# A change to a kernel

A Trainium2 kernel in raw Bass. Each change is traced through the code before it is run; then its result is given, and at the end why.

## The inputs

From the reference program:

~~~python
D_MODEL = 1024
BATCH = 1
SEQ = 256
DEPTH = 1
CHUNK = 64
N_MEM = 256
BRANCH_WIDTH = 512
N_BRANCH = 3
HEAD_DIM = 64
FOX_HEADS = BRANCH_WIDTH // HEAD_DIM
CONV_K = 3
CONV_GROUPS = 8
XA_HEADS = 4
XA_HEAD_DIM = BRANCH_WIDTH // XA_HEADS
Q_BLOCK = 128
N_EXPERTS = 32
TOP_K = 4
D_FF = D_MODEL
SWIGLU_ALPHA = 1.702
SWIGLU_LIMIT = 7.0
NORM_EPS = 1e-5
QK_EPS = 1e-6
PROJ_SPLITS = (BRANCH_WIDTH, BRANCH_WIDTH, BRANCH_WIDTH, FOX_HEADS,
               BRANCH_WIDTH, BRANCH_WIDTH, BRANCH_WIDTH, BRANCH_WIDTH, N_BRANCH * D_MODEL)
PROJ_COLS = 7 * BRANCH_WIDTH + FOX_HEADS + N_BRANCH * D_MODEL
kernel_name = 'hybrid_fox_shortconv_memxattn_moe'
_drawn_inputs = setup_inputs
def setup_inputs(seed: int = 0) -> dict:
    key = jax.random.key(seed)
    ks = jax.random.split(key, 24)
    L = DEPTH
    f32 = jnp.float32
    def nrm(k, shape, scale):
        return jax.random.normal(k, shape, f32) * scale
    return {
        'x': nrm(ks[0], (BATCH, SEQ, D_MODEL), 1.0),
        'mem': nrm(ks[1], (BATCH, N_MEM, D_MODEL), 1.0),
        'norm1_g': 1.0 + nrm(ks[2], (L, D_MODEL), 0.02),
        'w_in': nrm(ks[3], (L, D_MODEL, PROJ_COLS), D_MODEL ** -0.5),
        'b_forget': 3.0 + nrm(ks[4], (L, FOX_HEADS), 0.5),
        'b_gate': nrm(ks[5], (L, N_BRANCH, D_MODEL), 0.1),
        'fox_q_g': 1.0 + nrm(ks[6], (L, HEAD_DIM), 0.02),
        'fox_k_g': 1.0 + nrm(ks[7], (L, HEAD_DIM), 0.02),
        'conv_w': nrm(ks[8], (L, CONV_K, BRANCH_WIDTH), CONV_K ** -0.5),
        'mem_norm_g': 1.0 + nrm(ks[9], (L, D_MODEL), 0.02),
        'w_mem_kv': nrm(ks[10], (L, D_MODEL, 2 * BRANCH_WIDTH), D_MODEL ** -0.5),
        'xa_q_g': 1.0 + nrm(ks[11], (L, XA_HEAD_DIM), 0.02),
        'xa_k_g': 1.0 + nrm(ks[12], (L, XA_HEAD_DIM), 0.02),
        'w_branch': nrm(ks[13], (L, N_BRANCH, BRANCH_WIDTH, D_MODEL), BRANCH_WIDTH ** -0.5),
        'w_out': nrm(ks[14], (L, D_MODEL, D_MODEL), D_MODEL ** -0.5),
        'norm2_g': 1.0 + nrm(ks[15], (L, D_MODEL), 0.02),
        'w_router': nrm(ks[16], (L, D_MODEL, N_EXPERTS), D_MODEL ** -0.5),
        'b_router': nrm(ks[17], (L, N_EXPERTS), 0.01),
        'w_up': nrm(ks[18], (L, N_EXPERTS, D_MODEL, 2 * D_FF), D_MODEL ** -0.5),
        'b_up': nrm(ks[19], (L, N_EXPERTS, 2 * D_FF), 0.01),
        'w_down': nrm(ks[20], (L, N_EXPERTS, D_FF, D_MODEL), D_FF ** -0.5),
        'b_down': nrm(ks[21], (L, N_EXPERTS, D_MODEL), 0.01),
    }
def setup_inputs(seed=0):
    import zlib
    import numpy as np
    out = dict(_drawn_inputs(seed))
    spreads = {}
    factors = {'fox_q_g': 3.649,
     'fox_k_g': 14.236,
     'mem_norm_g': 4.431,
     'xa_q_g': 6.778,
     'xa_k_g': 5.674,
     'b_router': 9.037,
     'b_up': 24.32,
     'b_down': 28.024,
     'norm2_g': 3.4}
    for name, (base, spread) in spreads.items():
        noise = np.random.default_rng([zlib.crc32(name.encode()), seed]).standard_normal(out[name].shape)
        drawn = base * np.exp(spread * noise) if base else spread * noise
        out[name] = __import__('jax').numpy.asarray(drawn.astype(out[name].dtype))
    for name, factor in factors.items():
        out[name] = (out[name] * factor).astype(out[name].dtype)
    return out
~~~

## The kernel

This version passes the check below. Parts that the changes do not touch are left out, as marked.

~~~python
from contextlib import ExitStack
import concourse.bass as bass
from concourse import mybir
F32 = mybir.dt.float32
F32R = mybir.dt.float32r
BF16 = mybir.dt.bfloat16
I32 = mybir.dt.int32
U32 = mybir.dt.uint32
ALU = mybir.AluOpType
ACT = mybir.ActivationFunctionType
AX = mybir.AxisListType.X
P = 128
SEQ = 256
NT = SEQ // P
D = 1024
# ... lines 16 to 18 left out
FOX_H, FOX_D = 8, 64
MEM_H, MEM_D = 4, 128
NEXP, TOPK, FF = 32, 4, 1024
NORM_EPS, QK_EPS = 1e-5, 1e-6
ALPHA, LIMIT = 1.702, 7.0
SLOTS = 64
EXTRA = (SEQ * TOPK - 1) // SLOTS
EXTRA_COLS = EXTRA + 1
TABLE = NEXP + EXTRA_COLS + 4
NEG = -1.0e30
C_G1, C_GM, C_G2, C_CONV = 0, 8, 16, 24
C_XQ, C_XK, C_FQ, C_FK = 36, 37, 38, 39
NCOLS = 40
R_NEG, R_POS, R_END = 64, 96, 104
# ... lines 33 to 67 left out
JOBS = auxiliary_jobs()
JOB = {(kind, arg): n for n, (_, kind, arg) in enumerate(JOBS)}
SPLIT_JOBS = [n for n, (_, kind, _) in enumerate(JOBS) if kind in ("hT", "mT", "fox_y", "mem_y", "zT")]
# ... lines 71 to 76 stand in the diff
        self.nc, self.at, self.end = nc, start, end
    def place(self, name, shape, dt):
# ... lines 79 to 85 left out
def jobs_at(step):
    return [(n, kind, arg) for n, (s, kind, arg) in enumerate(JOBS) if s == step]
def hybrid_block(nc, x_d, mem_d, w_in, w_kv, w_branch, w_out, w_up, w_down,
                 cols_d, spread_d, wf_d, wr_d, b_gate, b_up, b_down, out):
    ctx = ExitStack()
    with ctx:
        def sb(name, shape, dt, where=None):
            return (where or always).place(name, shape, dt)
        def sem(name):
            return ctx.enter_context(nc.semaphore(name))
        base, top = -(-nc.sbuf_base // 32) * 32, nc.sbuf_base + nc.sbuf_bytes_remaining
# ... lines 97 to 99 left out
        ident = sb("ident", [P, P], F32)
        x1 = sb("x1", [P, NT, D], F32)
        cols = sb("cols", [P, NCOLS], F32)
        qcols = sb("qcols", [P, 2], F32)
        spread = sb("spread", [P, 40], F32)
        iota = sb("iota", [P, SLOTS], F32)
# ... lines 106 to 111 left out
        ident_rep = sb("ident_rep", [96, NEXP], BF16)
        tri_strict = sb("tri_strict", [P, P], BF16)
        block_tri = sb("block_tri", [96, 96], BF16)
        ones_bf = sb("ones_bf", [P, P], BF16)
        ones_f = sb("ones_f", [32, P], F32)
        iota_e = sb("iota_e", [32, 2], F32)
# ... lines 118 to 121 left out
        q_rows = sb("q_rows", [P, FOX_H, SEQ], F32, u)
        k_rows = sb("k_rows", [P, FOX_H, SEQ], F32, u)
# ... lines 124 to 150 left out
        yT_lo = [sb("y_fox_lo", [P, KB, SEQ], F32R, r), y_conv_lo, sb("y_mem_lo", [P, KB, SEQ], F32R, r)]
        y = Region(nc, start_y, end_y)
# ... lines 153 to 159 stand in the diff
        wf_hi = sb("wf_hi", [P, KD, FOX_H], F32R, y)
        wf_lo = sb("wf_lo", [P, KD, FOX_H], F32R, y)
        merged = sb("merged", [P, NT, D], F32, r)
# ... lines 163 to 167 left out
        gate_sel = sb("gate_sel", [96, 3, P], BF16, r)
# ... lines 169 to 192 left out
        exp_sel = sb("exp_sel", [96, TABLE], F32, m)
# ... lines 194 to 219 left out
        params_loaded = sem("params_loaded")
# ... lines 221 to 223 left out
        const_built = sem("const_built")
# ... lines 225 to 234 left out
        aux_ready = sem("aux_ready")
        aux_free = [sem(f"aux_free{b}") for b in range(4)]
        part_hi = sem("part_hi")
        squares = sem("squares")
# ... lines 239 to 245 stand in the diff
        conv_y = sem("conv_y")
# ... lines 247 to 321 left out
        def _(sp):
            def load_piece(p):
                if p >= 4:
                    sp.wait_ge(lo_done, 2 * (p - 4) + 2)
                sp.dma_start(raw[:, p % 4], piece_source(p)).then_inc(raw_loaded[p % 4], 16)
            for t in range(NT):
                sp.dma_start(x1[:, t], x_d[t * P:(t + 1) * P, :]).then_inc(x_loaded[t], 16)
            load_piece(0)
            for t in range(NT):
                sp.dma_start(mem_sb[:, t], mem_d[t * P:(t + 1) * P, :]).then_inc(mem_loaded[t], 16)
            for p in range(1, NP):
                load_piece(p)
                if 27 <= p < 27 + KD:
# ... lines 335 to 341 stand in the diff
            for m in range(4):
                sp.dma_start(w_down_ring[:, 2 * m:2 * m + 2],
                             w_down[0, 2 * m * P:(2 * m + 2) * P, :].rearrange("(k p) n -> p k n", p=P)
                             ).then_inc(down_loaded[m], 16)
            def load_item(expert, before):
                for k in range(KD):
                    sp.wait_ge(up_used[k], before)
# ... lines 349 to 351 left out
                for m in range(4):
                    sp.wait_ge(down_used[m] if m < 3 else y_done, before)
# ... lines 354 to 359 left out
            sp.wait_ge(meta_ready, 1)
# ... lines 361 to 366 left out
            for t in range(NT):
                for h in range(2):
                    sp.wait_ge(out_ready, 2 * t + h + 1)
                    sp.dma_start(out[t * P:(t + 1) * P, h * W:(h + 1) * W],
                                 x1[:, t, h * W:(h + 1) * W]).then_inc(stored, 16)
            sp.wait_ge(stored, 16 * 2 * NT)
        @block.gpsimd
        def _(pool):
            steps = [0]
            def chained(ins):
# ... lines 377 to 391 stand in the diff
                                                ALU.mult, ALU.add))
                nc.gpsimd.tensor_tensor(rstd[:, n, 0:count], ms[:, n, 0:count], minus_half[:, 0:count],
# ... lines 394 to 439 stand in the diff
                if n == 4:
                    rstd_of(5, MEM_D, 8, QK_EPS)
# ... lines 442 to 448 left out
                                        ALU.subtract).then_inc(brow_used, 1)
# ... lines 450 to 473 stand in the diff
                pool.wait_ge(parts_pool, t + 1)
            for t in range(NT):
                pool.wait_ge(parts_act, NT + t + 1)
# ... lines 477 to 483 stand in the diff
            act.dma_start(spread[:], spread_d).then_inc(params_loaded, 16)
            act.dma_start(wf[:], wf_d).then_inc(params_loaded, 16)
            def bias_rows(n):
# ... lines 487 to 490 left out
                else:
# ... lines 492 to 499 stand in the diff
                    if s >= 4:
                        act.wait_ge(half_used, s - 3)
                    nc.scalar.activation(w_hi[:, s % 4], raw[:, p % 4, 2 * h:2 * h + 2], ACT.Copy).then_inc(hi_done, 1)
# ... lines 503 to 505 left out
                ins = nc.scalar.activation(xs[:, t], x1[:, t], ACT.Square, accum_out=ss[:, 0, t:t + 1])
# ... lines 507 to 513 stand in the diff
                if kind in ("hT", "mT"):
                    hi, g = (hT_hi, C_G1) if kind == "hT" else (mT_hi, C_GM)
                    act.wait_ge(aux_ready, j + 1)
                    for i in range(2):
                        k = 2 * arg + i
                        ins = nc.scalar.activation(hi[:, k], bank[:, i * SEQ:(i + 1) * SEQ], ACT.Copy,
                                                   scale=cols[:, g + k:g + k + 1])
                    ins.then_inc(part_hi, 1)
# ... lines 522 to 528 stand in the diff
                elif kind in ("mkT", "xqT"):
                    dst, scale = (mkT, cols[:, C_XK:C_XK + 1]) if kind == "mkT" else (xqT, qcols[:, 1:2])
                    act.wait_ge(aux_ready, j + 1)
                    nc.scalar.activation(dst[:, 2 * arg:2 * arg + 2], bank[:, :].rearrange("p (h s) -> p h s", h=2),
                                         ACT.Copy, scale=scale).then_inc(free, 1)
                elif kind == "logit_f":
                    act.wait_ge(forget_neg, 1)
                    nc.scalar.activation(f_tmp[:, 2], f_tmp[:, 1], ACT.Exp).then_inc(act_step, 1)
# ... lines 537 to 544 stand in the diff
                    if n >= 2:
                        old = SMAX[n - 2]
                        act.wait_ge(aux_ready, JOB[old[0] + "_pT", old[1]] + 1)
                    edges = (0, P, 3 * P) if kind == "fox_s" else (0, SEQ, 2 * SEQ)
                    for t in range(NT):
                        c = slice(edges[t], edges[t + 1])
# ... lines 551 to 553 left out
                elif kind in ("fox_pT", "mem_pT"):
# ... lines 555 to 557 left out
                    if n >= 2:
                        old = SMAX[n - 2]
                        act.wait_ge(aux_ready, JOB[old[0] + "_y", old[1]] + 1)
                    nc.scalar.activation(pT[:, n % 2, 0:width], bank[:, 0:width], ACT.Copy).then_inc(free, 1)
                elif kind == "fox_y":
                    act.wait_ge(aux_ready, j + 1)
                    s = slice(64 * (arg % 2), 64 * (arg % 2) + 64)
                    nc.scalar.activation(yT_hi[0][s, arg // 2], bank[s, 0:SEQ], ACT.Copy).then_inc(part_hi, 1)
                elif kind == "mem_y":
                    act.wait_ge(aux_ready, j + 1)
                    nc.scalar.activation(yT_hi[2][:, arg], bank[:, 0:SEQ], ACT.Copy).then_inc(part_hi, 1)
                elif kind == "zT":
                    act.wait_ge(aux_ready, j + 1)
                    nc.scalar.activation(hT_hi[:, 2 * arg:2 * arg + 2], bank[:].rearrange("p (k s) -> p k s", k=2),
                                         ACT.Copy).then_inc(part_hi, 1)
            def finish_block(b):
# ... lines 574 to 595 left out
                elif kind == "cb":
                    act.wait_ge(conv_y, 1)
                    nc.scalar.activation(yT_hi[1][:], conv_out[:], ACT.Copy).then_inc(conv_hi, 1)
                elif kind == "gate":
# ... lines 600 to 603 left out
                    elif g <= 2:
# ... lines 605 to 609 left out
                    ins.then_inc(block_free[n % 2], 1)
# ... lines 611 to 618 stand in the diff
                    ins.then_inc(ss_ready[1], 1)
                    nc.scalar.activation(b_raw[:], ident[0:96, 0:1].to_broadcast([96, W]), ACT.Copy,
                                         scale=0.0).then_inc(act_step, 1)
                if step + 1 < NP:
                    split_hi(step + 1)
                if step > 0:
                    for j, kind, arg in jobs_at(step - 1):
# ... lines 626 to 636 left out
            for g in range(4):
                if g < NT:
                    act.wait_ge(x1s_ready, g + 1)
                    nc.scalar.activation(m_parts[:, 0, g], x1s[:, g], ACT.Copy).then_inc(parts_act, 1)
# ... lines 641 to 646 left out
            for t in range(NT):
                act.wait_ge(parts_pool, t + 1)
                nc.scalar.activation(m_parts[:, 1, t], x1r[:, t], ACT.Copy).then_inc(parts_act, 1)
# ... lines 650 to 653 left out
            nc.scalar.activation(aT[:, 0], ident[:], ACT.Copy).then_inc(aT_ready, 1)
            nc.scalar.activation(y_sb[:, 0:P], ident[:], ACT.Copy).then_inc(y_ready, 1)
            def item(n):
# ... lines 657 to 660 left out
                nc.scalar.activation(pick_wT[:].rearrange("p t s -> p (t s)"), bank_t[:, 0:NT * P],
                                     ACT.Copy).then_inc(pick_wT_ready, 1)
                act.wait_ge(aT_done, n)
                nc.scalar.activation(aT[:].rearrange("p k s -> p (k s)"), bank_t[:], ACT.Copy).then_inc(aT_ready, 1)
                act.wait_ge(y_done, n)
                nc.scalar.activation(y_sb[:], bank_cy[:], ACT.Copy).then_inc(y_ready, 1)
# ... lines 667 to 674 left out
        def _(dve):
            steps = [0]
            def chained(ins):
                steps[0] += 1
                ins.then_inc(dve_step, 1)
# ... lines 680 to 687 stand in the diff
                                            plain_f32(w_hi[:, s % 4]), ALU.subtract).then_inc(lo_done, 1)
            def finish_job(j, kind, arg):
                bank = aux[j % 4]
                free = aux_free[j % 4]
                if kind in ("hT", "mT"):
                    hi, lo, g = (hT_hi, hT_lo, C_G1) if kind == "hT" else (mT_hi, mT_lo, C_GM)
# ... lines 694 to 699 left out
                    ins.then_inc(free, 1)
                elif kind == "logit_f":
                    dve.wait_ge(aux_ready, j + 1)
                    dve.wait_ge(params_loaded, 16 * 3)
                    nc.vector.tensor_tensor(
                        f_tmp[:, 0], bank[:, 0:NT * FOX_H].rearrange("p (t h) -> p t h", t=NT),
                        spread[:, 0:FOX_H].unsqueeze(1).to_broadcast([P, NT, FOX_H]), ALU.add).then_inc(free, 1)
                    dve.wait_ge(free, j // 4 + 1)
# ... lines 708 to 714 stand in the diff
                    nc.vector.scalar_tensor_tensor(f_cols[:, :, R_POS:R_END], f_tmp[:, 0], 0.0, f_tmp[:, 3],
                                                   ALU.min, ALU.subtract).then_inc(dve_step, 1)
                    steps[0] += 1
# ... lines 718 to 723 stand in the diff
                    if n >= 2:
# ... lines 725 to 731 stand in the diff
                        nc.vector.tensor_copy(score[:, n % 2], bank[:]).then_inc(free, 1)
                    dve.wait_ge(free, j // 4 + 1)
# ... lines 734 to 737 left out
                elif kind in ("fox_y", "mem_y"):
# ... lines 739 to 745 left out
                    nc.vector.tensor_tensor(yT_lo[b][part], bank[s, 0:SEQ], plain_f32(yT_hi[b][part]),
                                            ALU.subtract).then_inc(free, 1)
                elif kind == "zT":
                    dve.wait_ge(part_hi, SPLIT_NO[j] + 1)
                    k = slice(2 * arg, 2 * arg + 2)
                    nc.vector.tensor_tensor(hT_lo[:, k], bank[:].rearrange("p (k s) -> p k s", k=2),
                                            plain_f32(hT_hi[:, k]), ALU.subtract).then_inc(free, 1)
# ... lines 753 to 771 left out
            def block_scale(b):
# ... lines 773 to 780 left out
                if n >= 4:
                    dve.wait_ge(aux_ready, JOB[{4: "qT", 5: "kT"}[n], 3] + 1)
# ... lines 783 to 788 left out
            def finish_block(b):
# ... lines 790 to 792 left out
                if kind == "cc":
# ... lines 794 to 804 left out
                    for c in range(KB):
                        tap = cols[:, C_CONV + c:C_CONV + c + 1]
                        nc.vector.tensor_scalar(conv_out[:, c], conv_u[:, c, 0:SEQ], tap, None,
                                                ALU.mult).then_inc(dve_step, 1)
                        steps[0] += 1
                    for j in (1, 2):
                        dve.wait_ge(dve_step, steps[0])
                        for c in range(KB):
                            tap = cols[:, C_CONV + j * KB + c:C_CONV + j * KB + c + 1]
                            nc.vector.scalar_tensor_tensor(conv_out[:, c], conv_u[:, c, j:j + SEQ], tap,
                                                           conv_out[:, c], ALU.mult, ALU.add).then_inc(dve_step, 1)
# ... lines 816 to 844 left out
                elif kind == "out":
                    half = slice(b[1] * W, (b[1] + 1) * W)
# ... lines 847 to 851 left out
            for t in range(NT):
# ... lines 853 to 865 stand in the diff
                    split_lo(step + 1)
# ... lines 867 to 879 left out
                if step == 0:
                    dve.wait_ge(rstd_ready, 2)
                    dve.wait_ge(aux_ready, JOB["hT", 3] + 1)
                    for t in range(NT):
                        nc.vector.tensor_scalar(xs[:, t], mem_sb[:, t], rstd[:, 1, t:t + 1], None,
                                                ALU.mult).then_inc(xs_ready, 1)
            dve.wait_ge(rstd_ready, 7)
            for t in range(NT):
                nc.vector.tensor_scalar(x1s[:, t], x1[:, t], rstd[:, 6, t:t + 1], None, ALU.mult).then_inc(x1s_ready, 1)
# ... lines 889 to 900 left out
            for t in range(NT):
                nc.vector.tensor_scalar(ntop[:, t:t + 1], top_v[:, t, 0:1], -1.0, None, ALU.mult
                                        ).then_inc(top_ready if t == NT - 1 else dve_step, 1)
            steps[0] += 1
            for t in range(NT):
# ... lines 906 to 912 stand in the diff
            chained(nc.vector.tensor_reduce(chosen[:], hot4[:].rearrange("p t k e -> p t e k"), AX, ALU.add))
            nc.vector.tensor_copy(chosen3[:], chosen[:].unsqueeze(2).to_broadcast([P, NT, 3, NEXP])
                                  ).then_inc(chosen_ready, 1)
            dve.wait_ge(soft_ready, 2)
            chained(nc.vector.reciprocal(top_den[:, :, 1:2], top_den[:, :, 0:1]))
# ... lines 918 to 924 stand in the diff
            slots = acc[1][:, 0:NT * NEXP].rearrange("p (t e) -> p t e", t=NT)
            chained(nc.vector.scalar_tensor_tensor(pos_tab[:, :, 0:NEXP], slots, 1.0, chosen[:], ALU.add, ALU.mult))
# ... lines 927 to 938 left out
            def build_bias_sel(col):
                nc.vector.tensor_scalar(bias_sel[:], ones_bf[0:96, 0:SLOTS], exp_sel[:, col], None,
                                        ALU.mult).then_inc(bias_sel_ready, 1)
            def move_gathered():
                nc.vector.tensor_tensor(xgT[:], bank_cy[:].rearrange("p (k s) -> p k s", k=KD),
                                        cols[:, C_G2:C_G2 + KD].unsqueeze(2).to_broadcast([P, KD, SLOTS]),
                                        ALU.mult).then_inc(xg_ready, 1)
# ... lines 946 to 954 left out
            nc.vector.tensor_copy(extra_bf[:], extra[:, 0:1].to_broadcast([96, 2])).then_inc(extra_ready, 1)
# ... lines 956 to 978 left out
            def item(n):
# ... lines 980 to 988 left out
                nc.vector.tensor_tensor(a_tok[:], glin[:], sig[:], ALU.mult).then_inc(a_ready, 1)
# ... lines 990 to 1008 left out
        def _(pe):
            def bank_of(j):
                if j >= 4:
                    pe.wait_ge(aux_free[j % 4], j // 4)
                return aux[j % 4]
            def job_read(kind, arg):
                j = JOB[kind, arg]
                pe.wait_ge(aux_free[j % 4], j // 4 + 1)
            def do_job(j, kind, arg):
# ... lines 1018 to 1024 stand in the diff
                            k = 2 * arg + i
                            ins = nc.tensor.transpose(bank[:, i * SEQ + t * P:i * SEQ + (t + 1) * P],
                                                      xs[:, t, k * P:(k + 1) * P], ident[:])
# ... lines 1028 to 1033 stand in the diff
                            for c, (a, w) in enumerate(((hT_hi, wf_hi), (hT_lo, wf_hi), (hT_hi, wf_lo))):
                                ins = nc.tensor.matmul(bank[:, t * FOX_H:(t + 1) * FOX_H], a[:, k, s], w[:, k],
                                                       start=(k == 0 and c == 0), stop=(k == KD - 1 and c == 2))
                elif kind == "cum":
# ... lines 1038 to 1052 left out
                elif kind in ("mkT", "xqT"):
                    bank = bank_of(j)
                    block_read(pe, (kind[:2],))
                    for i in range(2):
                        h = 2 * arg + i
                        for t in range(NT):
                            ins = nc.tensor.transpose(bank[:, i * SEQ + t * P:i * SEQ + (t + 1) * P],
                                                      tok[:, 0 if kind == "mkT" else 1, t, h * P:(h + 1) * P], ident[:])
                elif kind == "fox_s":
# ... lines 1062 to 1068 stand in the diff
                                     start=True, stop=True)
                    ins = nc.tensor.matmul(bank[:, P:3 * P], q_rows[0:R_END, arg, P:SEQ], k_rows[0:R_END, arg],
                                           start=True, stop=True)
                elif kind == "mem_s":
# ... lines 1073 to 1079 left out
                elif kind in ("fox_pT", "mem_pT"):
# ... lines 1081 to 1083 left out
                    order = [0, 1, 2] if kind == "fox_pT" else [0, 2, 1, 3]
# ... lines 1085 to 1117 left out
            def piece(p):
                b, half = PIECES[p]
                kind = b[0]
                n = BLOCK_NO[b]
                banks = acc[2 * (n % 2):2 * (n % 2) + 2]
# ... lines 1123 to 1130 stand in the diff
                    if b[1] == 0:
                        for h in range(FOX_H):
                            job_read("fox_y", h)
                    elif b[1] == 1:
# ... lines 1135 to 1138 left out
                if kind == "out" and b[1] == 0:
                    job_read("zT", 2 * half)
                    job_read("zT", 2 * half + 1)
                if kind == "proj":
                    a_hi, a_lo = yT_hi[b[1]], yT_lo[b[1]]
                elif kind in ("mk", "mv"):
                    a_hi, a_lo = mT_hi, mT_lo
                else:
# ... lines 1147 to 1153 stand in the diff
                                         start=True, stop=False)
# ... lines 1155 to 1160 stand in the diff
                        closing = last and h == 1 and i == 1
                        wh, wl = w_hi[:, s % 4, i], w_lo[:, s % 4, i]
                        if kind in ("cu", "cc", "cb"):
                            for c in range(KB):
                                dst = banks[c // 2][:, (c % 2) * SEQ:(c % 2 + 1) * SEQ]
                                cs = slice(c * P, (c + 1) * P)
# ... lines 1167 to 1184 left out
            for g in range(4):
                pe.wait_ge(x1s_ready, NT)
                if g == 0:
                    for b in range(4):
                        js = [j for j in range(len(JOBS)) if j % 4 == b]
                        pe.wait_ge(aux_free[b], len(js))
# ... lines 1191 to 1200 left out
            for t in range(NT):
                for k in range(KD):
                    ins = nc.tensor.matmul(acc[0][:, t * NEXP:(t + 1) * NEXP], h2T[:, k, t * P:(t + 1) * P], wr[:, k],
# ... lines 1204 to 1210 stand in the diff
            nc.tensor.matmul(acc[1][:, NEXP:2 * NEXP], tri_strict[:], hot[1], start=False, stop=True)
            for t in range(NT):
                ins = nc.tensor.matmul(acc[1][0:96, 2 * NEXP:2 * NEXP + 2],
                                       chosen3[:, t].rearrange("p a e -> p (a e)"), ones_bf[:, 0:2],
# ... lines 1215 to 1239 left out
            for t in range(NT):
                c = t * EXTRA_COLS
                nc.tensor.matmul(bank_lin[:, c:c + EXTRA_COLS], posT[:, 0, t], hot_x, start=True, stop=False)
                nc.tensor.matmul(bank_lin[:, c:c + EXTRA_COLS], ones_f[:], xt[0:32, 2], start=False, stop=True)
                nc.tensor.matmul(bank_lin[:, SEQ + c:SEQ + c + EXTRA_COLS], posT[:, 1, t], hot_x, start=True, stop=True)
            nc.tensor.matmul(bank_lin[0:1, 128:128 + EXTRA_COLS], iota_e[:, 0:1], hot_x, start=True, stop=True)
            nc.tensor.matmul(bank_lin[0:1, 128 + EXTRA_COLS:128 + EXTRA_COLS + 1], ones_f[:, 0:1],
# ... lines 1247 to 1253 stand in the diff
            def item(n):
# ... lines 1255 to 1315 left out
def kernel(**inputs):
# ... lines 1317 to 1320 left out
    cols = np.zeros((P, NCOLS), np.float32)
# ... lines 1322 to 1344 left out
~~~

## The check

Each version is built for the chip and then run in the instruction-level simulator with its race detector on. The run must end, and the outputs must be finite and agree with the reference within bounds. A version can fail by a data race, a semaphore race, a deadlock, NaN or inf, wrong values, a read of memory that it has not written, or a refusal by the build. The simulator fills memory that was never written with NaN and refuses most reads of bytes that still belong to an earlier tile.

## Change 1, to the kernel above

~~~diff
--- before.py
+++ after.py
@@ -71,6 +71,11 @@
 SPLIT_NO = {n: i for i, n in enumerate(SPLIT_JOBS)}
 SMAX = [("fox", h) for h in range(FOX_H)] + [("mem", h) for h in range(MEM_H)]
 SMAX_NO = {x: n for n, x in enumerate(SMAX)}
+CONSTANTS = ["ident", "q_clear", "k_clear", "k_ones", "f_cols", "fox_gain", "xa_gain", "q_hot", "mask0", "mask1",
+             "gate_sel", "tri_strict", "block_tri0", "block_tri1", "block_tri2", "iota", "iota_e", "ones_f",
+             "tables"]
+def built(name):
+    return CONSTANTS.index(name) + 1
 BYTES = {F32: 4, F32R: 4, BF16: 2, I32: 4, U32: 4}
 class Region:
     def __init__(self, nc, start, end):
@@ -153,7 +158,6 @@
         mask = sb("mask", [P, 3 * P], F32, y)
         tri_ones = sb("tri_ones", [P, SEQ], F32, y)
         head_hot = sb("head_hot", [P, FOX_H], F32, y)
-        cum = sb("cum", [P, SEQ], F32, y)
         f_cols = sb("f_cols", [P, NT, R_END], F32, y)
         f_tmp = sb("f_tmp", [P, 4, NT, FOX_H], F32, y)
         wf = sb("wf", [P, KD, FOX_H], F32, y)
@@ -239,7 +243,7 @@
         forget_neg = sem("forget_neg")
         forget_log = sem("forget_log")
         forget_ready = sem("forget_ready")
-        rows_ready = sem("rows_ready")
+        k_cum_ready = sem("k_cum_ready")
         max_ready = sem("max_ready")
         exp_ready = sem("exp_ready")
         prob_ready = sem("prob_ready")
@@ -335,7 +339,6 @@
                     if p == 27:
                         sp.wait_ge(aux_ready, JOB["mem_y", MEM_H - 1] + 1)
                         block_read(sp, ("cb",))
-                        sp.wait_ge(rows_ready, 1)
                     k = p - 27
                     sp.dma_start(w_up_ring[:, k], w_up[0, k * P:(k + 1) * P, :]).then_inc(up_loaded[k], 16)
             sp.wait_ge(lo_done, 2 * NP)
@@ -377,15 +380,17 @@
                 steps[0] += 1
                 ins.then_inc(pool_step, 1)
                 pool.wait_ge(pool_step, steps[0])
-            consts = [0]
-            def constant(ins):
-                consts[0] += 1
+            order = iter(CONSTANTS)
+            def constant(name, ins):
+                assert next(order) == name
                 ins.then_inc(const_built, 1)
-                pool.wait_ge(const_built, consts[0])
+                pool.wait_ge(const_built, built(name))
             chained(nc.gpsimd.memset(minus_half[:], -0.5))
             chained(nc.gpsimd.memset(ident[:], 0.0))
-            constant(nc.gpsimd.affine_select(out=ident[:], in_=ident[:], compare_op=ALU.not_equal, fill=1.0,
-                                             base=0, pattern=[[-1, P]], channel_multiplier=1))
+            constant("ident", nc.gpsimd.affine_select(out=ident[:], in_=ident[:], compare_op=ALU.not_equal, fill=1.0,
+                                                      base=0, pattern=[[-1, P]], channel_multiplier=1))
+            constant("q_clear", nc.gpsimd.memset(q_rows[64:P], 0.0))
+            constant("k_clear", nc.gpsimd.memset(k_rows[64:P], 0.0))
             def rstd_of(n, width, count, eps):
                 pool.wait_ge(ss_ready[n], 1)
                 chained(nc.gpsimd.tensor_scalar(ms[:, n, 0:count], ss[:, n, 0:count], 1.0 / width, eps,
@@ -394,46 +399,40 @@
                                         ALU.pow).then_inc(rstd_ready, 1)
                 pool.wait_ge(rstd_ready, n + 1)
             rstd_of(0, D, 2, NORM_EPS)
-            rstd_of(1, D, 2, NORM_EPS)
-            chained(nc.gpsimd.memset(tri_ones[:], 1.0))
-            constant(nc.gpsimd.affine_select(out=tri_ones[:], in_=tri_ones[:], compare_op=ALU.is_ge, fill=0.0,
-                                             base=0, pattern=[[1, SEQ]], channel_multiplier=-1))
-            chained(nc.gpsimd.memset(f_cols[:], 0.0))
-            pool.wait_ge(params_loaded, 16 * 3)
-            constant(nc.gpsimd.tensor_scalar(qcols[:, 0:1], cols[:, C_FQ:C_FQ + 1], FOX_D ** -0.5, None, ALU.mult))
-            constant(nc.gpsimd.tensor_scalar(qcols[:, 1:2], cols[:, C_XQ:C_XQ + 1], MEM_D ** -0.5, None, ALU.mult))
-            rstd_of(2, FOX_D, 16, QK_EPS)
-            chained(nc.gpsimd.memset(q_rows[64:P], 0.0))
-            chained(nc.gpsimd.memset(k_rows[64:P], 0.0))
             chained(nc.gpsimd.memset(head_hot[:], 0.0))
-            chained(nc.gpsimd.memset(k_rows[R_POS:R_END], 1.0))
             for row in (R_NEG, R_POS):
                 hot = head_hot[row:row + FOX_H]
                 chained(nc.gpsimd.affine_select(out=hot, in_=hot, compare_op=ALU.not_equal, fill=1.0,
                                                 base=0, pattern=[[-1, FOX_H]], channel_multiplier=1))
-            chained(nc.gpsimd.tensor_copy(q_rows[R_NEG:R_NEG + FOX_H],
-                                          head_hot[R_NEG:R_NEG + FOX_H].unsqueeze(2).to_broadcast([FOX_H, FOX_H, SEQ])))
-            pool.wait_ge(aux_free[JOB["cum", 0] % 4], JOB["cum", 0] // 4 + 1)
-            chained(nc.gpsimd.tensor_tensor(
-                q_rows[R_POS:R_END], cum[R_POS:R_END].unsqueeze(1).to_broadcast([FOX_H, FOX_H, SEQ]),
-                head_hot[R_POS:R_END].unsqueeze(2).to_broadcast([FOX_H, FOX_H, SEQ]), ALU.mult))
-            nc.gpsimd.tensor_copy(k_rows[R_NEG:R_NEG + FOX_H],
-                                  cum[R_NEG:R_NEG + FOX_H].unsqueeze(1).to_broadcast([FOX_H, FOX_H, SEQ])
-                                  ).then_inc(rows_ready, 1)
-            pool.wait_ge(rows_ready, 1)
-            rstd_of(3, FOX_D, 16, QK_EPS)
+            constant("k_ones", nc.gpsimd.memset(k_rows[R_POS:R_END], 1.0))
+            chained(nc.gpsimd.memset(tri_ones[:], 1.0))
+            chained(nc.gpsimd.affine_select(out=tri_ones[:], in_=tri_ones[:], compare_op=ALU.is_ge, fill=0.0,
+                                            base=0, pattern=[[1, SEQ]], channel_multiplier=-1))
+            constant("f_cols", nc.gpsimd.memset(f_cols[:], 0.0))
+            pool.wait_ge(params_loaded, 16 * 3)
+            constant("fox_gain", nc.gpsimd.tensor_scalar(qcols[:, 0:1], cols[:, C_FQ:C_FQ + 1], FOX_D ** -0.5, None,
+                                                         ALU.mult))
+            constant("xa_gain", nc.gpsimd.tensor_scalar(qcols[:, 1:2], cols[:, C_XQ:C_XQ + 1], MEM_D ** -0.5, None,
+                                                        ALU.mult))
+            rstd_of(1, D, 2, NORM_EPS)
+            constant("q_hot", nc.gpsimd.tensor_copy(
+                q_rows[R_NEG:R_NEG + FOX_H],
+                head_hot[R_NEG:R_NEG + FOX_H].unsqueeze(2).to_broadcast([FOX_H, FOX_H, SEQ])))
             chained(nc.gpsimd.memset(mask[:], 0.0))
-            for c in (0, 2 * P):
-                constant(nc.gpsimd.affine_select(out=mask[:, c:c + P], in_=mask[:, c:c + P], compare_op=ALU.is_ge,
-                                                 fill=NEG, base=0, pattern=[[-1, P]], channel_multiplier=1))
-            assert consts[0] == 6
+            for name, c in (("mask0", 0), ("mask1", 2 * P)):
+                constant(name, nc.gpsimd.affine_select(out=mask[:, c:c + P], in_=mask[:, c:c + P],
+                                                       compare_op=ALU.is_ge, fill=NEG, base=0, pattern=[[-1, P]],
+                                                       channel_multiplier=1))
             chained(nc.gpsimd.memset(ones_bf[:], 1.0))
             chained(nc.gpsimd.memset(ident_rep[:], 0.0))
             for g in range(3):
                 rep = ident_rep[32 * g:32 * g + 32]
                 chained(nc.gpsimd.affine_select(out=rep, in_=rep, compare_op=ALU.not_equal, fill=1.0,
                                                 base=0, pattern=[[-1, NEXP]], channel_multiplier=1))
-            constant(nc.gpsimd.tensor_copy(gate_sel[:], ident_rep[:, 0:3].unsqueeze(2).to_broadcast([96, 3, P])))
+            constant("gate_sel", nc.gpsimd.tensor_copy(gate_sel[:],
+                                                       ident_rep[:, 0:3].unsqueeze(2).to_broadcast([96, 3, P])))
+            rstd_of(2, FOX_D, 16, QK_EPS)
+            rstd_of(3, FOX_D, 16, QK_EPS)
             for n, (src, dst, c) in enumerate(bias_chunks):
                 if n == 2:
                     rstd_of(4, MEM_D, 8, QK_EPS)
@@ -450,24 +449,23 @@
                 pool.wait_ge(brow_used, n + 1)
             chained(nc.gpsimd.memset(tri_strict[:], 1.0))
             chained(nc.gpsimd.memset(block_tri[:], 0.0))
-            constant(nc.gpsimd.affine_select(out=tri_strict[:], in_=tri_strict[:], compare_op=ALU.is_ge, fill=0.0,
+            constant("tri_strict", nc.gpsimd.affine_select(out=tri_strict[:], in_=tri_strict[:], compare_op=ALU.is_ge, fill=0.0,
                                              base=-1, pattern=[[1, P]], channel_multiplier=-1))
             for g in range(3):
                 s = slice(32 * g, 32 * g + 32)
-                constant(nc.gpsimd.affine_select(out=block_tri[s, s], in_=ones_bf[s, 0:32], compare_op=ALU.is_ge,
+                constant(f"block_tri{g}", nc.gpsimd.affine_select(out=block_tri[s, s], in_=ones_bf[s, 0:32], compare_op=ALU.is_ge,
                                                  fill=0.0, base=-1, pattern=[[1, 32]], channel_multiplier=-1))
-            constant(nc.gpsimd.iota(iota[:], pattern=[[1, SLOTS]], base=0, channel_multiplier=0,
+            constant("iota", nc.gpsimd.iota(iota[:], pattern=[[1, SLOTS]], base=0, channel_multiplier=0,
                                     allow_small_or_imprecise_dtypes=True))
-            constant(nc.gpsimd.iota(iota_e[:], pattern=[[0, 2]], base=0, channel_multiplier=1,
+            constant("iota_e", nc.gpsimd.iota(iota_e[:], pattern=[[0, 2]], base=0, channel_multiplier=1,
                                     allow_small_or_imprecise_dtypes=True))
-            constant(nc.gpsimd.memset(ones_f[:], 1.0))
-            assert consts[0] == 14
+            constant("ones_f", nc.gpsimd.memset(ones_f[:], 1.0))
             rstd_of(6, D, 2, NORM_EPS)
             chained(nc.gpsimd.memset(zeros_bf[:], 0.0))
             chained(nc.gpsimd.memset(pos_tab[:], -1.0))
             chained(nc.gpsimd.memset(comb_tab[:], 0.0))
             chained(nc.gpsimd.memset(exp_sel[:], 0.0))
-            constant(nc.gpsimd.tensor_copy(exp_sel[:, 0:NEXP], ident_rep[:]))
+            constant("tables", nc.gpsimd.tensor_copy(exp_sel[:, 0:NEXP], ident_rep[:]))
             for t in range(NT):
                 pool.wait_ge(parts_act, t + 1)
                 nc.gpsimd.tensor_tensor(x1r[:, t], x1s[:, t], m_parts[:, 0, t], ALU.subtract).then_inc(parts_pool, 1)
@@ -477,7 +475,6 @@
                 nc.gpsimd.tensor_tensor(m_parts[:, 2, t], x1r[:, t], m_parts[:, 1, t],
                                         ALU.subtract).then_inc(parts_pool, 1)
                 pool.wait_ge(parts_pool, NT + t + 1)
-            assert consts[0] == 15
         @block.scalar
         def _(act):
             act.dma_start(cols[:], cols_d).then_inc(params_loaded, 16)
@@ -492,8 +489,8 @@
                     act.wait_ge(brow_used, n)
                 for g in range(3):
                     act.dma_start(b_raw[32 * g:32 * g + rows], src[:, c * W:(c + 1) * W]).then_inc(brow_loaded, 16)
-            def split_hi(p):
-                for h in range(2):
+            def split_hi(p, halves=(0, 1)):
+                for h in halves:
                     s = 2 * p + h
                     if h == 0:
                         act.wait_ge(raw_loaded[p % 4], 16 * (p // 4 + 1))
@@ -507,7 +504,6 @@
             ins.then_inc(ss_ready[0], 1)
             act.wait_ge(params_loaded, 16 * 3)
             nc.scalar.activation(wf_hi[:], wf[:], ACT.Copy).then_inc(wf_hi_done, 1)
-            split_hi(0)
             def finish_job(j, kind, arg):
                 bank = aux[j % 4]
                 free = aux_free[j % 4]
@@ -522,7 +518,7 @@
                 elif kind in ("qT", "kT"):
                     dst, scale = (q_rows, qcols[0:FOX_D, 0:1]) if kind == "qT" else \
                                  (k_rows, cols[0:FOX_D, C_FK:C_FK + 1])
-                    act.wait_ge(const_built, 4)
+                    act.wait_ge(const_built, built("xa_gain"))
                     act.wait_ge(aux_ready, j + 1)
                     nc.scalar.activation(dst[0:FOX_D, 2 * arg:2 * arg + 2], bank[0:FOX_D, :].rearrange(
                         "p (h s) -> p h s", h=2), ACT.Copy, scale=scale).then_inc(free, 1)
@@ -537,8 +533,11 @@
                     act.wait_ge(act_step, 2)
                     nc.scalar.activation(f_tmp[:, 3], f_tmp[:, 2], ACT.Ln, bias=1.0).then_inc(forget_log, 1)
                 elif kind == "cum":
+                    act.wait_ge(const_built, built("k_ones"))
                     act.wait_ge(aux_ready, j + 1)
-                    nc.scalar.activation(cum[64:R_END], bank[64:R_END, 0:SEQ], ACT.Copy).then_inc(free, 1)
+                    s = slice(R_NEG, R_NEG + FOX_H)
+                    nc.scalar.activation(k_rows[s], bank[s, 0:SEQ].unsqueeze(1).to_broadcast([FOX_H, FOX_H, SEQ]),
+                                         ACT.Copy).then_inc(k_cum_ready, 1)
                 elif kind in ("fox_s", "mem_s"):
                     n = SMAX_NO[kind[:3], arg]
                     act.wait_ge(max_ready, n + 1)
@@ -611,8 +610,10 @@
             bias_steps = [3, 5, 9, 11, 14, 16, 18, 20]
             for step in range(0, NP + 1):
                 if step == 0:
-                    for j, kind, arg in jobs_at(-1):
-                        finish_job(j, kind, arg)
+                    for h in range(2):
+                        split_hi(0, (h,))
+                        for j, kind, arg in jobs_at(-1)[2 * h:2 * h + 2]:
+                            finish_job(j, kind, arg)
                     for t in range(NT):
                         act.wait_ge(mem_loaded[t], 16)
                         ins = nc.scalar.activation(scratch[t], mem_sb[:, t], ACT.Square, accum_out=ss[:, 1, t:t + 1])
@@ -680,8 +681,8 @@
                 dve.wait_ge(dve_step, steps[0])
             def plain_f32(ap):
                 return ap.bitcast(F32)
-            def split_lo(p):
-                for h in range(2):
+            def split_lo(p, halves=(0, 1)):
+                for h in halves:
                     s = 2 * p + h
                     dve.wait_ge(hi_done, s + 1)
                     nc.vector.tensor_tensor(w_lo[:, s % 4], raw[:, p % 4, 2 * h:2 * h + 2],
@@ -708,7 +709,7 @@
                     nc.vector.scalar_tensor_tensor(f_tmp[:, 1], f_tmp[:, 0], -1.0, f_tmp[:, 0],
                                                    ALU.mult, ALU.min).then_inc(forget_neg, 1)
                     dve.wait_ge(forget_log, 1)
-                    dve.wait_ge(const_built, 3)
+                    dve.wait_ge(const_built, built("f_cols"))
                     nc.vector.scalar_tensor_tensor(f_cols[:, :, R_NEG:R_NEG + FOX_H], f_tmp[:, 0], 0.0, f_tmp[:, 3],
                                                    ALU.min, ALU.subtract).then_inc(dve_step, 1)
                     steps[0] += 1
@@ -718,6 +719,13 @@
                     dve.wait_ge(dve_step, steps[0])
                     nc.vector.tensor_scalar(f_cols[:, :, R_NEG:R_NEG + FOX_H], f_cols[:, :, R_NEG:R_NEG + FOX_H],
                                             -1.0, None, ALU.mult).then_inc(forget_ready, 1)
+                elif kind == "cum":
+                    dve.wait_ge(const_built, built("q_hot"))
+                    dve.wait_ge(k_cum_ready, 1)
+                    s = slice(R_POS, R_END)
+                    nc.vector.tensor_tensor(
+                        q_rows[s], bank[s, 0:SEQ].unsqueeze(1).to_broadcast([FOX_H, FOX_H, SEQ]),
+                        head_hot[s].unsqueeze(2).to_broadcast([FOX_H, FOX_H, SEQ]), ALU.mult).then_inc(free, 1)
                 elif kind in ("fox_s", "mem_s"):
                     n = SMAX_NO[kind[:3], arg]
                     edges = (0, P, 3 * P) if kind == "fox_s" else (0, SEQ, 2 * SEQ)
@@ -725,7 +733,7 @@
                         dve.wait_ge(exp_ready, 2 * (n - 2) + 2)
                     dve.wait_ge(aux_ready, j + 1)
                     if kind == "fox_s":
-                        dve.wait_ge(const_built, 6)
+                        dve.wait_ge(const_built, built("mask1"))
                         nc.vector.tensor_tensor(score[:, n % 2, 0:3 * P], bank[:, 0:3 * P], mask[:],
                                                 ALU.add).then_inc(free, 1)
                     else:
@@ -853,13 +861,14 @@
                 nc.vector.tensor_scalar(xs[:, t], x1[:, t], rstd[:, 0, t:t + 1], None, ALU.mult).then_inc(xs_ready, 1)
             dve.wait_ge(wf_hi_done, 1)
             nc.vector.tensor_tensor(wf_lo[:], wf[:], plain_f32(wf_hi[:]), ALU.subtract).then_inc(wf_lo_done, 1)
-            split_lo(0)
+            for h in range(2):
+                split_lo(0, (h,))
+                for j, kind, arg in jobs_at(-1)[2 * h:2 * h + 2]:
+                    finish_job(j, kind, arg)
             for step in range(0, NP + 1):
                 here = jobs_at(step - 1)
                 for j, kind, arg in here:
                     if kind in ("fox_s", "mem_s"):
-                        finish_job(j, kind, arg)
-                    elif kind == "hT":
                         finish_job(j, kind, arg)
                 done = [b for b in BLOCKS if LAST_PIECE[b] == step - 1]
                 if step + 1 < NP:
@@ -906,7 +915,7 @@
                 ins = nc.vector.max_index(top_i[:, t], top_v[:, t], logits[:, t])
             chained(ins)
             chained(nc.vector.tensor_copy(top_f[:], top_i[:]))
-            dve.wait_ge(const_built, 14)
+            dve.wait_ge(const_built, built("ones_f"))
             wide4 = [P, NT, TOPK, NEXP]
             chained(nc.vector.tensor_tensor(hot4[:], iota[:, 0:NEXP].unsqueeze(1).unsqueeze(1).to_broadcast(wide4),
                                             top_f[:, :, 0:TOPK].unsqueeze(3).to_broadcast(wide4), ALU.is_equal))
@@ -918,7 +927,7 @@
             chained(nc.vector.tensor_tensor(top_e[:], top_e[:], top_den[:, :, 1:2].to_broadcast([P, NT, TOPK]),
                                             ALU.mult))
             chained(nc.vector.tensor_tensor(hot4w[:], hot4[:], top_e[:].unsqueeze(3).to_broadcast(wide4), ALU.mult))
-            dve.wait_ge(const_built, 15)
+            dve.wait_ge(const_built, built("tables"))
             chained(nc.vector.tensor_reduce(comb_tab[:, :, 0:NEXP], hot4w[:].rearrange("p t k e -> p t e k"),
                                             AX, ALU.add))
             dve.wait_ge(slots_ready, 1)
@@ -1018,7 +1027,7 @@
                 if kind in ("hT", "mT"):
                     pe.wait_ge(xs_ready, 2 if kind == "hT" else 4)
                     if kind == "hT":
-                        pe.wait_ge(const_built, 1)
+                        pe.wait_ge(const_built, built("ident"))
                     bank = bank_of(j)
                     for i in range(2):
                         for t in range(NT):
@@ -1028,6 +1037,8 @@
                 elif kind == "logit_f":
                     bank = bank_of(j)
                     pe.wait_ge(wf_lo_done, 1)
+                    for g in range(4):
+                        job_read("hT", g)
                     for t in range(NT):
                         s = slice(t * P, (t + 1) * P)
                         for k in range(KD):
@@ -1062,7 +1073,8 @@
                     bank = bank_of(j)
                     if arg == 0:
                         job_read("qT", 3)
-                        pe.wait_ge(rows_ready, 1)
+                        pe.wait_ge(const_built, built("q_hot"))
+                        job_read("cum", 0)
                     if arg % 2 == 0:
                         job_read("kT", arg // 2)
                     nc.tensor.matmul(bank[:, 0:P], q_rows[0:R_END, arg, 0:P], k_rows[0:R_END, arg, 0:P],
@@ -1123,8 +1135,6 @@
                 last = p == LAST_PIECE[b]
                 if half == 0 and n >= 2:
                     pe.wait_ge(block_free[n % 2], n // 2)
-                if p == 0:
-                    job_read("hT", 3)
                 if b == ("mk",) and half == 0:
                     job_read("mT", 3)
                 if kind == "proj" and b[2] == 0:
@@ -1147,7 +1157,7 @@
                     a_hi, a_lo = hT_hi, hT_lo
                 if kind == "gate" and half == 0:
                     if n == BLOCK_NO[("gate", 1, 0)]:
-                        pe.wait_ge(const_built, 7)
+                        pe.wait_ge(const_built, built("gate_sel"))
                         pe.wait_ge(brow_used, 2)
                     for t in range(NT):
                         nc.tensor.matmul(banks[t][:], gate_sel[:, b[1]], bias_gate[:, b[2] * W:(b[2] + 1) * W],
@@ -1155,6 +1165,8 @@
                 for h in range(2):
                     s = 2 * p + h
                     pe.wait_ge(lo_done, s + 1)
+                    if p < 2:
+                        job_read("hT", s)
                     for i in range(2):
                         k = half * KB + 2 * h + i
                         opening = half == 0 and h == 0 and i == 0
@@ -1204,7 +1216,7 @@
                                            start=(k == 0), stop=(k == KD - 1))
             ins.then_inc(logits_ready, 1)
             pe.wait_ge(chosen_ready, 1)
-            pe.wait_ge(const_built, 14)
+            pe.wait_ge(const_built, built("ones_f"))
             hot = [chosen3[:, t, 0] for t in range(NT)]
             nc.tensor.matmul(acc[1][:, 0:NEXP], tri_strict[:], hot[0], start=True, stop=True)
             nc.tensor.matmul(acc[1][:, NEXP:2 * NEXP], ones_bf[:], hot[0], start=True, stop=False)
@@ -1247,7 +1259,7 @@
                              extra[0:32, 0:1], start=True, stop=True
                              ).then_inc(list_ready, 1)
             pe.wait_ge(meta_ready, 1)
-            pe.wait_ge(const_built, 15)
+            pe.wait_ge(const_built, built("tables"))
             for b in range(4):
                 ins = nc.tensor.matmul(acc[b][:], zeros_bf[:, 0:P], zeros_bf[:], start=True, stop=True)
             ins.then_inc(scattered, 1)
~~~

### Trace

1. The hunks, in order.
 - `CONSTANTS` and `built(name)` replace hand counts. `cum` (1 KiB per partition) leaves region `y`, and `rows_ready` becomes `k_cum_ready`.
 - SP at p = 27 loses `sp.wait_ge(rows_ready, 1)`.
 - Pool: named constants; `q_clear` and `k_clear` come before `rstd_of(0)`; `head_hot`, `k_ones`, `tri_ones`, `f_cols`, the gains, `rstd_of(1)`, `q_hot`, masks and `gate_sel` come before `rstd_of(2)`. The two Pool instructions that read `cum` are gone.
 - ACT: `split_hi` takes halves, "cum" writes `k_rows[64:72]` from PSUM, and step 0 alternates halves with hT jobs.
 - DVE: `split_lo` takes halves, a new "cum" branch writes `q_rows[96:104]`, and hT jobs move before the step loop.
 - PE: `logit_f` reads four hT jobs, `fox_s` waits for `q_hot` and `cum`, and pieces 0 and 1 wait per hT job.
 - The remaining numeric waits become names.

2. Does the list match the issue order? Pool issues ident, q_clear, k_clear, k_ones, f_cols, fox_gain, xa_gain, q_hot, mask0, mask1, gate_sel, tri_strict, block_tri0 to 2, iota, iota_e, ones_f, tables. That is 19 names in the list's order, so `assert next(order) == name` holds each time. The values are ident 1, k_ones 4, f_cols 5, xa_gain 7, q_hot 8, mask1 10, gate_sel 11, ones_f 18, tables 19. Each increment is followed by `pool.wait_ge(const_built, built(name))`, so one ordered producer meets every wait. The PE's list called `order` is in another function.

3. `tri_ones` has no number now. Who orders its read by the cum matmul? Pool chains its `affine_select` before f_cols (5). DVE waits `built("f_cols")` before it writes `f_cols` and increments `forget_ready`. The PE's cum operands and waits are left out. A matmul that reads the finished `f_cols` must follow that DVE work, and so follows `tri_ones` too. An old literal 2 there would be weaker, but harmless under that order.

4. Row contents. Pool clears partitions 64..127 of both row tensors, then sets `k_rows[96:104]` to 1 and copies `head_hot` into `q_rows[64:72]`. ACT waits k_ones (4), which covers k_clear (3), then writes `k_rows[64:72]`. DVE waits q_hot (8), which covers q_clear (2) and both `head_hot` selects, then writes `q_rows[96:104]`. Rows 72..95 stay 0 in both. The matmul over `0:R_END` = 104 rows reads only written partitions: 0..63 come from the qT and kT jobs. The products are the old ones: hot times the cum at R_NEG, and the cum at R_POS times 1. No intermediate dtype changes, since `cum` was F32.

5. Operands of the two new instructions. ACT reads PSUM partitions 64..71 with a zero step over 8 heads, 256 columns each; the output is [8, 8, 256] F32 in SBUF. DVE reads `bank[96:104]`, its one PSUM tensor, and `head_hot[96:104]`, its one SBUF tensor. The Trainium skill's PSUM page allows VectorE at most one tensor input from PSUM, which holds. Partitions come from dim 0 and the later steps stay inside the row. GpSimd gets no PSUM operand.

6. Do ACT and DVE collide in the cum bank? `dve.wait_ge(k_cum_ready, 1)` puts DVE after the completed ACT read. They use different quadrants as well. ACT no longer increments `free` for cum and DVE does so once, so the bank's count is unchanged. The next PE user waits on `free`, which comes after both reads.

7. Is the DVE branch reached? The first loop of a step runs only fox_s and mem_s. The loop for other kinds is in left-out lines 867 to 879. It must run `logit_f` and `zT`; whether its filter also admits cum is not printed. No printed line excludes it, so this remains residual doubt.

8. Does DVE waiting for ACT form a cycle? ACT needs k_ones, which Pool issues without waiting on cum, and `aux_ready`. DVE needs q_hot, behind `rstd_of(1)`. That needs `ss_ready[1]`, which ACT raises in step 0, and `params_loaded`. Neither needs the cum job. Within one step DVE runs score jobs first, so fox_s in the same step as cum would block: PE fox_s waits for `job_read("cum", 0)`. The step table is left out, so the separation of the two cannot be counted.

9. The hT restructuring. ACT does half 0, hT 0 and 1, half 1, hT 2 and 3. DVE does the same with the lo parts. DVE waits `hi_done` 1, then `part_hi` for jobs 0 and 1, then `hi_done` 2, then the other two. Each value comes from ACT in the same order. ACT's hT jobs need PE transposes, which need `xs_ready` 2, issued by DVE before its loop, and ident (1). Pool's added clears before `rstd_of(0)` wait on nobody. No cycle.

10. Does `[2 * h:2 * h + 2]` drop a job? It covers four jobs, and there are four hT jobs of two k each. A `logit_f` at step −1 would have read hT ahead of the old `job_read("hT", 3)` of piece 0, with no wait for it in the old branch. So `logit_f` sits later. Its four new reads now cover hT when piece 1 has not yet waited.

11. PE pieces: p = 0 has s = 0, 1 and k = 0, 1 then 2, 3, matching hT 0 and 1. For p = 1 as the second half, s = 2, 3 and k = 4, 5 then 6, 7, matching hT 2 and 3. If p = 1 were another block's first half, it would need k = 0..3, already waited for. Later pieces have all four waits behind them. `aux_free` for hT comes from DVE's lo write, which follows `part_hi`, so both parts are ready.

12. SP at p = 27 without `rows_ready`. The readers and writers to protect are those of `q_rows` and `k_rows` in u, the `cum` job among them. PE fox_s waits for q_hot and cum, and for the score banks freed by DVE after mask1. The `mem_y` job is later on PE and SP waits for its `aux_ready`. The dropped wait is covered. `gate_sel` is in r; its reader has `built("gate_sel")`.

13. Does an early q_clear or mask write hit another live tensor? The old clear came after `rstd_of(2)`; now it may overlap the mem load. The placement of `mem_sb` is left out. `q_rows` and `k_rows` are in u, and no printed line puts an early tensor on those bytes. The question stays open on unseen lines only.

14. Pool deadlock: Pool used to wait for cum's bank and now does not. `rstd_of(2)` and `rstd_of(3)` keep their order, so `rstd_ready` counts 1, 2, 3, 4 as before. DVE's `rstd_ready` 2 needs only constants and the parameter loads. `xqT` reads `qcols[:, 1:2]` after an ACT wait for xa_gain if a qT job precedes it, as with the old 4.

15. Weighing. No printed line yields a fault. The riskiest new access is DVE's write of `q_rows[96:104]` from PSUM while Pool and ACT handle neighbouring rows. It is closed by `dve.wait_ge(const_built, built("q_hot"))`, `dve.wait_ge(k_cum_ready, 1)` and PE's `job_read("cum", 0)`. The residual risks are an aliased early clear, and a DVE filter or step table that leaves cum unfinished. The forecast is a pass.

Verdict before the run: it passes the check (chance of passing: 82 in 100).

### Result

The version passed the check.

## Why change 1 passed

A near version failed with a data race:

~~~text
RaceCondition: Single-core race (core 0)
READ(hT_hi_85) without proper synchronization with prior op WRITE(hT_hi_85) which is Activation instruction #13, but this READ is only synchronized with Activation instructions through #12.
Prior Instruction I-705 : ACT Activation wait:S[aux_ready]>=3 out=[dt.float32r@hT_hi_85_set+1024:[[2048, 128], [1, 256]]] in=[dt.float32@aux2_set:[[512, 128], [1, 256]], 0, dt.float32@cols_51_set+4:[[40, 128], [1, 1]], 0] func=ActivationFunctionType.Copy 
[cut]
~~~

From that version to this one:

~~~diff
--- before.py
+++ after.py
@@ -1038,4 +1038,6 @@
                     bank = bank_of(j)
                     pe.wait_ge(wf_lo_done, 1)
+                    for g in range(4):
+                        job_read("hT", g)
                     for t in range(NT):
                         s = slice(t * P, (t + 1) * P)
~~~

The weak place is the removal of piece 0's `if p == 0: job_read("hT", 3)`. That wait let everything later on the PE queue read all of `hT_hi` and `hT_lo`. Its replacement is staged: `if p < 2: job_read("hT", s)`, with s = 0, 1 in piece 0 and s = 2, 3 in piece 1. The `logit_f` branch loops over all eight k, and its own `pe.wait_ge(wf_lo_done, 1)` orders only the split of `wf`.

The near version had no wait for hT jobs 1 to 3 in that branch. Its message names an ACT write of `hT_hi` at element 1024 of a 2048-element row. That is k = 4 at 256 columns each, the first half of job 2, matching `aux_ready>=3`, `aux2` and `cols` element 4. The reader was ordered only through ACT #12, and the write is #13. The message does not name the reader; it is likely a `logit_f` matmul, since the only difference is the loop `for g in range(4): job_read("hT", g)` there.

Each `job_read` waits on `aux_free`. For an hT job its increment comes from the DVE branch that writes `hT_lo`, so one wait covers both parts, although the DVE wait on ACT there is left out. The rule comes from the code and the message: a reader of all k needs a wait that covers all four jobs.

On a chip. No chip run of this version is shown, and a pass in the simulator leaves that open.

The trace in hindsight. The forecast was right. Step 10 decided it: "Its four new reads now cover hT when piece 1 has not yet waited", the near version's fault exactly. Step 15 nevertheless ranked the write of `q_rows[96:104]` as riskiest.

Step 14 is false in "DVE's rstd_ready 2 needs only constants and the parameter loads": `rstd_of(1)` also waits `ss_ready[1]`, raised after ACT's mem squares, as step 8 says.

Steps 3, 7, 8, 12 and 13 rested partly on left-out lines: the cum matmul, the DVE filter, the step table and region placement. For the simulator, the pass settles that cum is finished, that fox_s does not block it, and that the early clears and SP's dropped wait race with nothing.

To carry over. When a wait for all parts of a tensor at a queue's first consumer is split into per-part waits, list every other reader on that queue that had relied on it, and check that each one which reads all parts has waits behind it that cover all of them, its own or earlier ones on that queue.
